# A change to a kernel

A Trainium2 kernel in raw Bass. Each change is traced through the code before it is run; then its result is given, and at the end why.

## The inputs

From the reference program:

~~~python
D_MODEL = 1024
BATCH = 1
SEQ = 256
DEPTH = 1
DEC_BATCH = 8
DEC_SEQ = 4
PAST_LEN = 2048
PAGE_SIZE = 128
SSD_HEAD_DIM = 64
SSD_D_INNER = D_MODEL
SSD_HEADS = SSD_D_INNER // SSD_HEAD_DIM
SSD_GROUPS = 2
SSD_HEADS_PER_GROUP = SSD_HEADS // SSD_GROUPS
SSD_STATE = 128
SSD_CONV = 4
SSD_CHUNK = 128
SSD_CONV_DIM = SSD_D_INNER + 2 * SSD_GROUPS * SSD_STATE
S5_WIDTH = D_MODEL // 2
S5_GROUP_CH = 16
S5_GROUPS = S5_WIDTH // S5_GROUP_CH
S5_STATE = 64
N_BRANCHES = 2
IN_Z = SSD_D_INNER
IN_XBC = SSD_CONV_DIM
IN_DT = SSD_HEADS
IN_U = S5_WIDTH
IN_GATE = N_BRANCHES * D_MODEL
IN_TOTAL = IN_Z + IN_XBC + IN_DT + IN_U + IN_GATE
IN_SPLITS = (IN_Z, IN_Z + IN_XBC, IN_Z + IN_XBC + IN_DT, IN_Z + IN_XBC + IN_DT + IN_U)
N_EXPERTS = 16
N_EXPERT_GROUPS = 4
EXPERTS_PER_GROUP = N_EXPERTS // N_EXPERT_GROUPS
TOP_K = 2
D_EXPERT = 512
EPS = 1e-6
kernel_name = 'hybrid_ssd_s5_moe_step'
~~~

The reference program's inputs, by name, type and shape:

~~~text
x_prompt: float32 [1, 256, 1024]
x_sample: float32 [8, 4, 1024]
state_ssm: float32 [1, 8, 16, 64, 128]
state_conv: float32 [1, 8, 3, 1536]
state_s5_re: float32 [1, 8, 32, 64]
state_s5_im: float32 [1, 8, 32, 64]
c_prompt: float32 [1, 1024]
c_sample: float32 [8, 1024]
w_in: float32 [1, 1024, 5136]
conv_w: float32 [1, 4, 1536]
conv_b: float32 [1, 1536]
dt_bias: float32 [1, 16]
a_log: float32 [1, 16]
d_ssd: float32 [1, 16]
ssd_norm_w: float32 [1, 1024]
w_out_a: float32 [1, 1024, 1024]
s5_a_re: float32 [1, 32, 64]
s5_a_im: float32 [1, 32, 64]
s5_log_dt: float32 [1, 32]
s5_b_re: float32 [1, 32, 64, 16]
s5_b_im: float32 [1, 32, 64, 16]
s5_c_re: float32 [1, 32, 16, 64]
s5_c_im: float32 [1, 32, 16, 64]
s5_d: float32 [1, 512]
w_glu: float32 [1, 512, 2048]
w_out: float32 [1, 1024, 1024]
norm1_w: float32 [1, 1024]
norm2_w: float32 [1, 1024]
w_ada: float32 [1, 1024, 6144]
b_ada: float32 [1, 6144]
w_router: float32 [1024, 16]
b_router: float32 [16]
w1: float32 [1, 16, 1024, 512]
w3: float32 [1, 16, 1024, 512]
w2: float32 [1, 16, 512, 1024]
final_norm_w: float32 [1024]
~~~

## The kernel

This version passes the check below. Parts that the changes do not touch are left out, as marked.

~~~python
from contextlib import ExitStack
import concourse.bass as bass
from concourse import mybir
F32 = mybir.dt.float32
I32 = mybir.dt.int32
ALU = mybir.AluOpType
ACT = mybir.ActivationFunctionType
AX_X = mybir.AxisListType.X
P = 128
BANK = 512
D = 1024
KD = D // P
NBATCH, LSAMP = 8, 4
TP, TS = 256, NBATCH * LSAMP
T = TP + TS
CH = 128
CHUNKS = [(0, 128), (128, 128), (256, 32)]
NC = 1 + NBATCH
H, HD, NS = 16, 64, 128
G = 2
CONV = 4
XBC = D + 2 * G * NS
XT = XBC // P
S5G, S5N, S5C = 32, 64, 16
S5T = S5G * S5N // P
UT = S5G * S5C // P
NE, NG, EPG = 16, 4, 4
FE = 512
FT = FE // P
CAP = 64
PAIRS = NE // 2
MAXPASS = -(-T // CAP)
EPS = 1e-6
IN_XBC, IN_DT, IN_U, IN_GATE = D, D + XBC, D + XBC + H, D + XBC + H + S5G * S5C
TWO_PI = 6.283185307179586
TWO_PI_HI = 6.28125
ROUND = 12582912.0
PI_IN = 3.1415925
BIG = 1e30
SLOT = 4096
NR = 5
MOE_SLOTS = [3, 4, 0, 1, 2, 5]
U_ADA1, U_U, U_XBC, U_Z, U_GATE, U_GLU, U_ADA2, U_OUTA, U_OUT, N_UNITS = 0, 4, 5, 8, 10, 14, 16, 24, 26, 28
def uses(slot):
    return len([n for n in range(N_UNITS) if n % NR == slot])
def ada_unit(i):
    return U_ADA1 + i if i < 4 else U_ADA2 + i - 4
def hybrid_decoder_step(nc, a, o):
    with ExitStack() as ctx:
        def sb(name, cols, dt=F32):
            return ctx.enter_context(nc.sbuf_tensor(name, [P, cols], dt))
        def sem(name):
            return ctx.enter_context(nc.semaphore(name))
        def part(region, off, *shape):
            n = 1
            for s in shape:
                n *= s
            v = region[:, off:off + n]
            if len(shape) == 2:
                return v.rearrange("p (a b) -> p a b", b=shape[1])
            if len(shape) == 3:
                return v.rearrange("p (a b c) -> p a b c", b=shape[1], c=shape[2])
            return v
# ... lines 64 to 73 left out
        zT = part(z_r, 0, KD, T)
# ... lines 75 to 92 left out
        nv, ny, nt = (part(u_r, k * T, T) for k in range(3))
# ... lines 94 to 115 left out
        MT = part(hT_r, 0, 4, T)
        h_out = part(hT_r, 1152, 8, P)
        cT = part(sb("c_features", KD * 32), 0, KD, 32)
        ada_s = part(sb("ada_sum", 512), 0, 512)
        mod = part(sb("modulation", 48 * NC), 0, 48, NC)
        amul = part(sb("norm_scale", KD * NC), 0, KD, NC)
# ... lines 122 to 128 left out
        sel9 = sb("fold_rows", 32)
# ... lines 130 to 158 left out
        ps = ctx.enter_context(nc.psum_tensor("psum", [P, 8, BANK], F32))
        nw1, nw2, ssdw = pc1[:, 0:8], pc1[:, 8:16], pc1[:, 16:24]
        convw = pc1[:, 24:72].rearrange("p (k j) -> p k j", j=XT)
        convb, s5d, fnw, dskip = pc1[:, 72:84], pc1[:, 84:88], pc1[:, 88:96], pc1[:, 96:104]
# ... lines 163 to 170 left out
        dte_pre, q_msk, sm_in, sm_exp = sem("dte_pre"), sem("q_masked"), sem("softmax_in"), sem("softmax_exp")
        sel_one, pos_dn, yo_done = sem("sel_one"), sem("positions_down"), sem("yo_done")
        expd = sem("expanded")
        c_silu, cT_ps, cT_ok = sem("c_silu"), sem("cT_ps"), sem("cT_ok")
# ... lines 175 to 177 left out
        var_ok, rs_ok = sem("var_ok"), sem("rs_ok")
        ada_cp, adaT_ps, mod_ok = sem("ada_cp"), sem("adaT_ps"), sem("mod_ok")
        h_ok = sem("h_ok")
        tile_ps, tile_ev = sem("tile_ps"), sem("tile_ev")
# ... lines 182 to 194 left out
        h0_ps, h0_cp, yo_ps, ss_ps, ss_ok, ss_out = sem("h0_ps"), sem("h0_cp"), sem("yo_ps"), sem("ss_ps"), sem("ss_ok"), sem("ss_out")
        q_ps, q_diff, q_exp, q_mt, q_y, q_yev = sem("q_ps"), sem("q_diff"), sem("q_exp"), sem("q_mt"), sem("q_y"), sem("q_yev")
        bm_ok, ca_ps, yn_ok = sem("bm_ok"), sem("ca_ps"), sem("yn_ok")
        outa_ps, mrg_ok = sem("outa_ps"), sem("merged_ok")
        mix_ps, x1_ok = sem("mix_ps"), sem("x1_ok")
        h2_ok, h2t_ps, h2t_ok = sem("h2_ok"), sem("h2t_ps"), sem("h2t_ok")
        lg_ps, top_ok, pos_ps, route_ok = sem("logits_ps"), sem("top_ok"), sem("pos_ps"), sem("route_ok")
        sel_ok, xe_ps, xe_ok = sem("sel_ok"), sem("xe_ps"), sem("xe_ok")
        w1_ps, w3_ps, act_s, act_ok = sem("w1_ps"), sem("w3_ps"), sem("act_silu"), sem("act_ok")
        aT_ps, aT_ok, pT_ok = sem("aT_ps"), sem("aT_ok"), sem("pT_ok")
        w2_ps, ye_ok, cmb_ps, cmb_ok = sem("w2_ps"), sem("ye_ok"), sem("combine_ps"), sem("combine_ok")
        x2_ok, fin_ok, fin_ps, fin_cp = sem("x2_ok"), sem("fin_ok"), sem("fin_ps"), sem("fin_cp")
        st_conv, st_s5, st_hp, st_y = sem("st_conv"), sem("st_s5"), sem("st_ssm_prompt"), sem("st_y")
        st_hs = [sem("st_ssm_even"), sem("st_ssm_odd")]
        dve_chain, act_chain, pool_chain = sem("dve_chain"), sem("act_chain"), sem("pool_chain")
        def linker(eng, chain):
            n = [0]
            def link(ins):
                n[0] += 1
                ins.then_inc(chain, 1)
                eng.wait_ge(chain, n[0])
            return link
        def ring_tile(slot, k):
            base = ring[:, slot * SLOT:(slot + 1) * SLOT] if slot < NR else mix_r[:, 0:SLOT]
            return base.rearrange("p (k n) -> p k n", k=k)
        def unit_tile(n, k):
            return ring_tile(n % NR, k)
        def sample(v):
            return v.rearrange("p (b l) -> p b l", l=LSAMP)
        h2_tok = part(tok_r, 0, 3, D)
        y_tok = part(tok_r, 0, 3, D)
        yacc = part(xbc_r, 0, KD, T)
        selw = part(xbc_r, KD * T, 3, 2, CAP)
        selw2 = selw.rearrange("p c e s -> p c (e s)")
        selo = part(xbc_r, KD * T + 384, 3, 2, CAP)
        selo2 = selo.rearrange("p c e s -> p c (e s)")
        Xe = part(gate_r, 0, KD, P)
        hs_ = part(gate_r, 1024, FE)
        act_e = part(gate_r, 1536, FE)
        actT = part(gate_r, 2048, FT, P)
        y_e = part(gate_r, 2560, D)
        pT = part(gate_r, 3584, T)
        r_ = part(z_r, 0, 40, 3 * NE)
        score, sel, comb, posm, s_all = (r_[:, k, :].rearrange("p (c e) -> p c e", e=NE) for k in range(5))
        tiles = ([("u", j) for j in range(UT)] + [("x", j) for j in range(XT)]
                 + [("z", j) for j in range(KD)] + [("g", j) for j in range(2 * KD)])
        T_XBC, T_Z, NT = UT, UT + XT, len(tiles)
        def s5_steps(n):
            return [i for i in range(S5T) if (3 * i) // 2 == n]
# ... lines 244 to 270 left out
            def pair_weights(pair, used):
                for r, (w, k) in enumerate((("w1", KD), ("w1", KD), ("w3", KD), ("w3", KD), ("w2", FT), ("w2", FT))):
                    s = MOE_SLOTS[r]
                    sp.wait_ge(unit_used, used(r))
                    src = a[w][0, bass.ds(2 * pair + r % 2, 1), :, :].rearrange("e (k p) n -> p (e k) n", p=P)
                    sp.dma_start(ring_tile(s, k), src).then_inc(landed[s], 16)
            def first_used(r):
                if r == 5:
                    sp.wait_ge(st_hp, 16)
                    for q in range(2):
                        sp.wait_ge(st_hs[q], 16 * KD // 2)
                    return U_OUT
                return max(n for n in range(N_UNITS) if n % NR == MOE_SLOTS[r]) + 1
# ... lines 284 to 300 left out
        def _(pool):
            link = linker(pool, pool_chain)
            g = nc.gpsimd
            def keep(out, in_, pattern, mult, base, op=ALU.is_ge):
                return g.affine_select(out=out, in_=in_, compare_op=op, fill=0.0, base=base,
                                       pattern=pattern, channel_multiplier=mult)
# ... lines 307 to 325 left out
            g.iota(iota[:], [[1, CAP]], base=0, channel_multiplier=0,
                   allow_small_or_imprecise_dtypes=True).then_inc(consts, 1)
            g.iota(keyg[:], [[-1, NG]], base=NG, channel_multiplier=0,
                   allow_small_or_imprecise_dtypes=True).then_inc(consts, 1)
            g.iota(keye[:], [[-1, NE]], base=NE, channel_multiplier=0,
                   allow_small_or_imprecise_dtypes=True).then_inc(consts, 1)
            pool.wait_ge(rot_u, 1)
            wc, ws = [s5c[:, 0, :], s5c[:, 2, :]], [s5c[:, 1, :], s5c[:, 3, :]]
# ... lines 334 to 336 left out
            J = 64
            ta, tb = part(mix_r, off + 2048, S5T, J), part(mix_r, off + 3072, S5T, J)
            while k < TP:
                wcb = wc[lv % 2].unsqueeze(2)
                wsb = ws[lv % 2].unsqueeze(2)
                for j0 in range(0, k, J):
# ... lines 343 to 345 left out
                    A, B = ta[:, :, 0:kk], tb[:, :, 0:kk]
# ... lines 347 to 389 left out
        def _(pe):
            def mm(out, lhsT, rhs, first, last):
                return nc.tensor.matmul(out, lhsT, rhs, start=first, stop=last, skip_group_check=True)
            def tr(out, in_):
                return nc.tensor.transpose(out, in_, ident[0:in_.shape[0], 0:in_.shape[0]])
            def wait_unit(n):
                pe.wait_ge(landed[n % NR], 16 * (n // NR + 1))
# ... lines 397 to 404 left out
            for j in range(KD):
                last = tr(ps[:, 6, j * NC:(j + 1) * NC], c_in[0:NC, j * P:(j + 1) * P])
            last.then_inc(cT_ps, 1)
            pe.wait_ge(ld_state5, 32)
# ... lines 409 to 413 left out
            last.then_inc(cT_ps, 1)
            def square_sum(bank, n, first, last):
                pe.wait_ge(sq_ok, n + 1)
                mm(ps[:, bank, 0:T], ones[:], sq[:, n % 2, :], first, last).then_inc(sq_used, 1)
            def square_sums(bank, tiles_, base):
                for j in range(tiles_):
                    square_sum(bank, base + j, j == 0, j == tiles_ - 1)
            pe.wait_ge(ld_x, 32)
            for j in range(KD):
                if j >= 2:
                    pe.wait_ge(x_ok, j - 1)
                for i, (t0, n) in enumerate(CHUNKS):
                    last = tr(ps[:, j % 2, t0:t0 + n], x_tok[0:n, i, j * P:(j + 1) * P])
                last.then_inc(x_ps, 1)
                if j:
                    square_sum(4, j - 1, j == 1, False)
            square_sum(4, KD - 1, False, True)
            def ada(i):
                n = ada_unit(i)
                w = unit_tile(n, KD)
                wait_unit(n)
                pe.wait_ge(cT_ok, 1)
                if i >= 1:
                    pe.wait_ge(ada_cp, i)
                for r in range(2):
                    for c in range(4):
                        last = mm(ps[32 * c:32 * c + 32, 5, :], cT[:, 4 * r + c, :], w[:, 4 * r + c, :], r == 0, r == 1)
                last.then_inc(unit_used, 1)
            def ada_turn(i):
                pe.wait_ge(ada_cp, i + 1)
                if i >= 1:
                    pe.wait_ge(mod_ok, i)
                for c in range(4):
                    last = mm(ps[:, 6, c * NC:(c + 1) * NC], ada_s[:, c * P:(c + 1) * P], sel9[:, 0:NC], c == 0, c == 3)
                last.then_inc(adaT_ps, 1)
            pe.wait_ge(par_ok, 2)
            for i in range(4):
                ada(i)
                ada_turn(i)
            pe.wait_ge(h_ok, KD)
            def tile(t):
                n = U_U + t // 4
                w = unit_tile(n, KD)
                wait_unit(n)
                if t >= 2:
                    pe.wait_ge(tile_ev, t - 1)
                for k in range(KD):
                    last = mm(ps[:, t % 2, 0:T], w[:, k, (t % 4) * P:(t % 4 + 1) * P], hT[:, k, :], k == 0, k == KD - 1)
                last.then_inc(tile_ps, 1)
                if t % 4 == 3:
                    pe.wait_ge(tile_ps, t + 1)
                    pe.nop().then_inc(unit_used, 1)
            for t in range(T_Z):
                tile(t)
            pe.wait_ge(ld_wdt, 16)
            for i, (t0, n) in enumerate(CHUNKS):
                for k in range(KD):
                    last = mm(ps[0:n, 2, i * H:(i + 1) * H], hT[:, k, t0:t0 + n], w_dt[:, k, :], k == 0, k == KD - 1)
            last.then_inc(dt_ps, 1)
            pe.wait_ge(blk5, 2)
# ... lines 474 to 488 left out
            def s5_in(i):
                a_, r = i // 4, 32 * (i % 4)
                if i < 2:
                    pe.wait_ge(s5w_ok, 4)
                    pe.wait_ge(tail_cp, 1)
                    pe.wait_ge(tile_ev, UT)
                else:
                    pe.wait_ge(s5_xused, i - 1)
                for q in range(2):
                    last = mm(ps[:, 2 + 2 * (i % 2) + q, 0:T], bT[r:r + 32, q, a_, :], uT[r:r + 32, a_, :], True, True)
                last.then_inc(s5_x, 1)
            def s5_out(i):
                a_, r = i // 4, 32 * (i % 4)
                pe.wait_ge(s5_h, i + 1)
                if r == 0 and a_ >= 2:
                    pe.wait_ge(s5_yev, a_ - 1)
                for q in range(2):
                    last = mm(ps[r:r + 32, 6 + a_ % 2, 0:TP], cTs5[:, q, a_, r:r + 32], h5[:, 2 * (i % 2) + q, :], q == 0, q == 1)
                last.then_inc(s5_hused, 1)
            for t in range(T_Z, NT):
# ... lines 509 to 543 left out
            for i, (t0, n) in enumerate(CHUNKS):
                for gr in range(G):
                    o_ = (i % 2) * 256 + gr * n
                    last = mm(ps[0:n, 4 + i // 2, o_:o_ + n], xbcT[:, KD + gr, t0:t0 + n], xbcT[:, KD + G + gr, t0:t0 + n], True, True)
            last.then_inc(cb_ps, 1)
            for i, (t0, n) in enumerate(CHUNKS):
                up, on = (upper, ones) if i < 2 else (supper_r, same_r)
                mm(ps[0:n, 5, 128 + 32 * i:144 + 32 * i], up[0:n, 0:n], da3[0:n, i, :], True, True)
                mm(ps[0:n, 5, 144 + 32 * i:160 + 32 * i], on[0:n, 0:n], da3[0:n, i, :], True, True)
            for hp in range(KD):
                for q in range(2):
                    last = mm(ps[64 * q:64 * q + HD, 5, 256 + hp * TS:256 + (hp + 1) * TS],
                              da3[0:TS, 2, 2 * hp + q:2 * hp + q + 1].to_broadcast([TS, HD]), supper_r[0:TS, :], True, True)
            last.then_inc(acs_ps, 1)
            pe.wait_ge(glu_ev, KD)
# ... lines 559 to 568 left out
            for i in range(2):
# ... lines 570 to 572 left out
                for gr in range(G):
                    last = mm(ps[:, 2 + gr, :], B_tok[:, i, gr * NS:(gr + 1) * NS], Xs[:, i, gr * 512:(gr + 1) * 512], True, True)
                last.then_inc(st_ps, 1)
            for hp in range(KD):
# ... lines 577 to 589 left out
                    pe.wait_ge(bm_ok, 2)
                    pe.wait_ge(xs_ok, 3)
                if hp >= 2:
                    pe.wait_ge(ss_ok, hp - 1)
                for q in range(2):
                    last = mm(ps[:, 2 + 2 * (hp % 2) + q, :], Xs[0:TS, 2, hp * P:(hp + 1) * P], Bm[0:TS, gr, q * 512:(q + 1) * 512], True, True)
                last.then_inc(ss_ps, 1)
                pe.wait_ge(h0_cp, 2 * hp + 2)
                for b in range(NBATCH):
                    last = mm(ps[:, 7, hp * TS + b * LSAMP:hp * TS + (b + 1) * LSAMP], h0T[:, hp % 2, b * NS:(b + 1) * NS],
                              xbcT[:, KD + G + gr, TP + b * LSAMP:TP + (b + 1) * LSAMP], True, True)
                last.then_inc(yo_ps, 1)
            pe.wait_ge(ss_ok, KD)
            for j in range(KD):
                last = tr(ps[:, 2 + j // 4, (j % 4) * P:(j % 4 + 1) * P], hfT[:, j // 4, (j % 4) * P:(j % 4 + 1) * P])
            last.then_inc(hf_ps, 1)
            pe.wait_ge(hf_cp, 1)
            for qd in range(4):
                if qd:
                    pe.wait_ge(q_diff, 3 * qd)
                    pe.wait_ge(q_exp, 3 * qd)
                for i, (t0, n) in enumerate(CHUNKS):
                    for h4 in range(4):
                        h = 4 * qd + h4
                        up = upper if i < 2 else supper_r
                        last = mm(ps[0:(P if i < 2 else TS), (2, 3, 1)[i], h4 * n:(h4 + 1) * n],
                                  da3[0:n, i, h:h + 1].to_broadcast([n, P if i < 2 else TS]), up[0:n, 0:n], True, True)
                last.then_inc(q_ps, 1)
                ada(4 + 2 * qd)
                ada_turn(4 + 2 * qd)
                pe.wait_ge(q_mt, 3 * (qd + 1))
                for h4 in range(4):
                    h = 4 * qd + h4
                    gr, j = h // (H // G), h // 2
                    if h4 % 2 == 0 and j >= 2:
                        pe.wait_ge(q_yev, j - 1)
                    bank = (0, 4)[j % 2]
                    out = ps[64 * (h % 2):64 * (h % 2) + HD, bank, :]
                    xh = slice(h * HD, (h + 1) * HD)
                    mm(out[:, 0:CH], Xdt[:, 0, xh], MT[:, h4, 0:CH], True, True)
                    mm(out[:, CH:TP], Xdt[:, 1, xh], MT[:, h4, CH:TP], True, False)
                    mm(out[:, CH:TP], h1T[:, gr, (h % 8) * HD:(h % 8 + 1) * HD], CTs[:, h4, :], False, True)
                    last = mm(out[:, TP:T], Xdt[0:TS, 2, xh], MT[0:TS, h4, TP:T], True, True)
                    if h4 % 2 == 1:
                        last.then_inc(q_y, 1)
                ada(5 + 2 * qd)
                ada_turn(5 + 2 * qd)
            pe.wait_ge(mod_ok, 12)
            pe.wait_ge(yo_done, 1)
            for gr in range(G):
                square_sums(6 + gr, 4, 8 + 4 * gr)
            def project(unit0, bank, src, banks_ps, freed, src_ok):
                for j in range(KD):
                    n = unit0 + j // 4
                    wait_unit(n)
                    w = unit_tile(n, KD)
                    if j >= 2:
                        pe.wait_ge(freed, j - 1)
                    for k in range(KD):
                        if j == 0:
                            pe.wait_ge(src_ok, k + 1)
                        last = mm(ps[:, bank + j % 2, 0:T], w[:, k, (j % 4) * P:(j % 4 + 1) * P], src[:, k, :], k == 0, k == KD - 1)
                    last.then_inc(banks_ps, 1)
                    if j % 4 == 3:
                        pe.wait_ge(banks_ps, j + 1)
                        pe.nop().then_inc(unit_used, 1)
            project(U_OUTA, 2, zT, outa_ps, mrg_ok, yn_ok)
            project(U_OUT, 0, gates, mix_ps, x1_ok, mrg_ok)
            square_sums(4, KD, 16)
            pe.wait_ge(h2_ok, KD)
            pe.wait_ge(ld_wrt, 16)
            for i, (t0, n) in enumerate(CHUNKS):
                for k in range(KD):
                    last = mm(ps[0:n, 6, i * NE:(i + 1) * NE], hT[:, k, t0:t0 + n], w_rt[:, k, :], k == 0, k == KD - 1)
            last.then_inc(lg_ps, 1)
            for i, (t0, n) in enumerate(CHUNKS):
# ... lines 666 to 672 left out
            for i, (t0, n) in enumerate(CHUNKS):
                for i2 in range(i + 1):
                    m = CHUNKS[i2][1]
                    mm(ps[0:n, 7, i * NE:(i + 1) * NE], (strict if i2 == i else ones)[0:m, 0:n], s_all[0:m, i2, :], i2 == 0, i2 == i)
            for i, (t0, n) in enumerate(CHUNKS):
                last = mm(ps[:, 7, 48:64], ones[0:n, :], s_all[0:n, i, :], i == 0, i == 2)
            last.then_inc(pos_ps, 1)
            def experts(v):
                first = isinstance(v, int)
                def ring_wait(r):
                    s = MOE_SLOTS[r]
                    pe.wait_ge(landed[s], (v + uses(s) + 1) * 16 if s < NR else (v + 1) * 16)
                pe.wait_ge(sel_ok, v + 1)
                if not first:
                    pe.wait_ge(cmb_ok, 8 * v)
                for j in range(KD):
                    for i, (t0, n) in enumerate(CHUNKS):
                        last = mm(ps[:, j // 4, (j % 4) * P:(j % 4 + 1) * P], h2_tok[0:n, i, j * P:(j + 1) * P], selo2[0:n, i, :], i == 0, i == 2)
                last.then_inc(xe_ps, 1)
                for i, (t0, n) in enumerate(CHUNKS):
# ... lines 693 to 695 left out
                for wi, (out, done) in enumerate(((ps[:, 2, :], w1_ps), (ps[:, 3, :], w3_ps))):
                    ring_wait(2 * wi)
                    ring_wait(2 * wi + 1)
                    for k in range(KD):
                        for e in range(2):
                            w = ring_tile(MOE_SLOTS[2 * wi + e], KD)
                            last = mm(out[64 * e:64 * e + 64, :], Xe[:, k, 64 * e:64 * e + 64], w[:, k, :], k == 0, k == KD - 1)
                            if k == KD - 1:
                                last.then_inc(unit_used, 1)
# ... lines 705 to 724 left out
                for j in range(KD):
                    if j >= 2:
                        pe.wait_ge(cmb_ok, 8 * v + (j - 1))
                    mm(ps[:, (7, 4)[j % 2], 0:T], y_e[:, j * P:(j + 1) * P], pT[:, :], True, True).then_inc(cmb_ps, 1)
            pe.wait_ge(h2t_ok, 6)
            pe.wait_ge(route_ok, 1)
# ... lines 731 to 747 left out
        def _(act):
            link = linker(act, act_chain)
            def f(out, in_, func=ACT.Copy, **kw):
                return nc.scalar.activation(out, in_, func, **kw)
            def load(out, in_, s):
                act.dma_start(out, in_).then_inc(s, 16)
# ... lines 754 to 784 left out
            act.wait_ge(ld_c, 32)
            f(c_in[0:NC, :], c_in[0:NC, :], ACT.Silu).then_inc(c_silu, 1)
            n_sq = [0]
            def square(src):
                q = n_sq[0]
                if q >= 2:
                    act.wait_ge(sq_used, q - 1)
                f(sq[:, q % 2, :], src, ACT.Square).then_inc(sq_ok, 1)
                n_sq[0] += 1
# ... lines 794 to 798 left out
            n_rs = [0]
            def rsqrt(v, y):
                n_rs[0] += 1
                act.wait_ge(var_ok, n_rs[0])
                link(f(y, v, ACT.Ln))
                f(y, y, ACT.Exp, scale=-0.5).then_inc(rs_ok, 1)
# ... lines 805 to 813 left out
            def conv_silu(j):
                act.wait_ge(conv_acc, j + 1)
                acc = part(z_r, (j % 2) * 312, 312)
                f(xbcT[:, j, 0:TP], acc[:, 0:TP], ACT.Silu).then_inc(conv_ok, 1)
                f(sample(xbcT[:, j, TP:T]), rows_sample(acc)[:, :, 0:LSAMP], ACT.Silu).then_inc(conv_ok, 1)
            def rows_sample(v):
                n = v.shape[-1] - 259
                if n == 56:
                    return v[:, 259:315].rearrange("p (b l) -> p b l", l=7)
                return bass.AP(v.tensor, v.offset + 259, [list(v.ap[0]), [7, NBATCH], [1, LSAMP]])
# ... lines 824 to 847 left out
            for t, (kind, j) in enumerate(tiles):
# ... lines 849 to 851 left out
                if kind == "z":
                    f(zT[:, j, :], ps[:, t % 2, 0:T], ACT.Silu).then_inc(tile_ev, 1)
                else:
                    if j == KD:
# ... lines 856 to 860 left out
            act.wait_ge(s5f_ps, 1)
            link(f(ada_s[:, 0:256], ps[:, 3, 0:256]))
            f(ada_s[0:S5T, 256:512], ps[0:S5T, 3, 256:512]).then_inc(s5f_cp, 1)
            act.wait_ge(s5f_cp, 1)
            for q, (ns, npr) in enumerate((("s5_re_sample", "s5_re_prompt"), ("s5_im_sample", "s5_im_prompt"))):
                act.dma_start(o[ns][0].rearrange("b (i q) s -> (b i) (q s)", q=2), ada_s[:, q * P:(q + 1) * P]).then_inc(st_s5, 16)
                act.dma_start(o[npr][0, 0].rearrange("(i q) s -> i (q s)", q=2),
                              ada_s[0:S5T, 256 + q * P:256 + (q + 1) * P]).then_inc(st_s5, 16)
            h0_src = a["state_ssm"][0].rearrange("b (j q) p n -> j (q p) b n", q=2)
            h0_dst = o["ssm_sample"][0].rearrange("b (j q) p n -> j (q p) b n", q=2)
            def h0v(j):
                return h0[:, j % 2, :].rearrange("p (b n) -> p b n", n=NS)
# ... lines 873 to 896 left out
                    f(h0T[:, hp % 2, q * 512:(q + 1) * 512], ps[:, q, :]).then_inc(h0_cp, 1)
                if hp >= 1:
                    act.wait_ge(ss_ok, hp)
                    act.dma_start(h0_dst[hp - 1], h0v(hp - 1)).then_inc(st_hs[(hp - 1) % 2], 16)
                if 1 <= hp < KD - 1:
                    act.wait_ge(st_hs[(hp - 1) % 2], 16 * ((hp - 1) // 2 + 1))
                    act.dma_start(h0v(hp + 1), h0_src[hp + 1]).then_inc(ld_h0[(hp + 1) % 2], 16)
            act.wait_ge(ss_ok, KD)
            act.dma_start(h0_dst[KD - 1], h0v(KD - 1)).then_inc(st_hs[1], 16)
            act.wait_ge(hf_ps, 1)
            f(h_out[:, :, :].rearrange("p (a j) n -> p a (j n)", a=2), ps[:, 2:4, :]).then_inc(hf_cp, 1)
            act.wait_ge(hf_cp, 1)
            act.dma_start(o["ssm_prompt"][0, 0].rearrange("(j q) p n -> (q p) j n", q=2), h_out).then_inc(st_hp, 16)
            for qd in range(4):
                act.wait_ge(q_diff, 3 * qd + 3)
                if qd:
                    act.wait_ge(q_y, 2 * qd)
                f(CTs[:, :, :].rearrange("p h q -> p (h q)"), ps[:, 3, :], ACT.Exp).then_inc(q_exp, 1)
                act.wait_ge(q_msk, 2 * qd + 2)
                f(MT[:, :, 0:TP], MT[:, :, 0:TP], ACT.Exp).then_inc(q_exp, 1)
                f(MT[0:TS, :, TP:T], MT[0:TS, :, TP:T], ACT.Exp).then_inc(q_exp, 1)
            for gr in range(G):
                for j in range(4 * gr, 4 * gr + 4):
                    act.wait_ge(q_yev, j + 1)
                    square(zT[:, j, :])
            for gr in range(G):
                rsqrt(nv, ny)
            for j in range(KD):
                act.wait_ge(x1_ok, j + 1)
                square(xT[:, j, :])
            rsqrt(nv, ny)
            for i, (t0, n) in enumerate(CHUNKS):
                for q in range(2):
                    act.wait_ge(h2t_ps, 2 * i + q + 1)
                    f(h2_tok[0:n, i, q * 512:(q + 1) * 512], ps[0:n, q, :]).then_inc(h2t_ok, 1)
            act.wait_ge(sm_in, 1)
            f(score, score, ACT.Exp).then_inc(sm_exp, 1)
            def experts(v):
                act.wait_ge(xe_ps, 2 * v + 1)
                f(Xe[:, :, :].rearrange("p (a j) s -> p a (j s)", a=2), ps[:, 0:2, :]).then_inc(xe_ok, 1)
                act.wait_ge(w1_ps, v + 1)
                f(hs_[:, :], ps[:, 2, :], ACT.Silu).then_inc(act_s, 1)
                act.wait_ge(aT_ps, v + 1)
                f(actT[:, :, :].rearrange("p f s -> p (f s)"), ps[:, 4, :]).then_inc(aT_ok, 1)
                act.wait_ge(w2_ps, v + 1)
                f(y_e[:, :].rearrange("p (a n) -> p a n", a=2), ps[:, 5:7, :]).then_inc(ye_ok, 1)
            act.wait_ge(route_ok, 1)
            experts(0)
# ... lines 945 to 951 left out
            for j in range(KD):
                act.wait_ge(x2_ok, j + 1)
                square(xT[:, j, :])
            rsqrt(nv, ny)
            for i, (t0, n) in enumerate(CHUNKS):
                act.wait_ge(fin_ps, i + 1)
                f(y_tok[0:n, i, :].rearrange("p (a n) -> p a n", a=2), ps[0:n, 0:2, :]).then_inc(fin_cp, 1)
        @block.vector
        def _(dve):
            link = linker(dve, dve_chain)
            v = nc.vector
            def tt(out, x, y, op):
                return v.tensor_tensor(out, x, y, op)
            def ts(out, x, s1, s2, op0, op1=None):
                return v.tensor_scalar(out, x, s1, s2, op0, op1) if op1 is not None else v.tensor_scalar(out, x, s1, s2, op0)
            def stt(out, x, s, y, op0, op1):
                return v.scalar_tensor_tensor(out=out, in0=x, scalar=s, in1=y, op0=op0, op1=op1)
            v.memset(ones[:], 1.0).then_inc(vconsts, 1)
# ... lines 970 to 972 left out
            for c in range(4):
                last = v.tensor_copy(sel9[32 * c:32 * c + 32, :], ident[32 * c:32 * c + 32, 32 * c:32 * c + 32])
            last.then_inc(vconsts, 1)
            v.tensor_reduce(par2[:], par8[:].rearrange("p (q h) -> p q h", q=2), AX_X, ALU.add).then_inc(vconsts, 1)
# ... lines 977 to 986 left out
            dve.wait_ge(cT_ps, 1)
            v.tensor_copy(cT[:, :, 0:NC], ps[:, 6, 0:KD * NC].rearrange("p (k c) -> p k c", c=NC)).then_inc(cT_ok, 1)
            dve.wait_ge(cT_ps, 2)
            link(v.tensor_copy(csT.rearrange("p j k -> p (j k)"), ps[:, 3, 0:XT * 24]))
            dve.wait_ge(x_ps, KD)
            v.tensor_copy(st5_flat, ps[:, 5, 0:256]).then_inc(par_ok, 1)
            C = [s5c[:, k, :] for k in range(24)]
# ... lines 994 to 999 left out
            link(ts(t0_, t0_, -ROUND, None, ALU.add))
            link(stt(r, t0_, -TWO_PI_HI, th, ALU.mult, ALU.add))
            link(stt(r, t0_, -(TWO_PI - TWO_PI_HI), r, ALU.mult, ALU.add))
            link(ts(r, r, PI_IN, -PI_IN, ALU.min, ALU.max))
            link(ts(t1_, r, TWO_PI / 4, -TWO_PI, ALU.is_gt, ALU.mult))
            link(stt(r2, r, TWO_PI / 4, t1_, ALU.add, ALU.add))
            ts(r2, r2, PI_IN, -PI_IN, ALU.min, ALU.max).then_inc(dsc, 1)
            dve.wait_ge(trig, 4)
# ... lines 1008 to 1035 left out
            dve.wait_ge(cT_ps, 1)
            for q, sign in enumerate((1.0, -1.0)):
                for hh in range(2):
                    link(ts(cblk[:, q, :, 64 * hh:64 * hh + 64], c_raw[:, q], par2[:, hh:hh + 1], sign, ALU.mult, ALU.mult))
            v.memset(npf[:, 0:1], 0.0).then_inc(blk5, 2)
            def norm_scale(bank, count, width, vv, y, t, n):
                dve.wait_ge(sq_used, count)
                ts(vv, ps[:, bank, 0:T], 1.0 / width, EPS, ALU.mult, ALU.add).then_inc(var_ok, 1)
                dve.wait_ge(rs_ok, n)
                link(tt(t, vv, y, ALU.mult))
                link(tt(t, t, y, ALU.mult))
                link(ts(t, t, -0.5, 1.5, ALU.mult, ALU.add))
                link(tt(y, y, t, ALU.mult))
            def ada(i):
                dve.wait_ge(unit_used, ada_unit(i) + 1)
                if i >= 1:
                    dve.wait_ge(adaT_ps, i)
                if i == 4:
                    dve.wait_ge(st_s5, 64)
                v.tensor_copy(ada_s[:, :], ps[:, 5, :]).then_inc(ada_cp, 1)
                dve.wait_ge(adaT_ps, i + 1)
                tt(mod[:, 4 * i:4 * i + 4, :], ps[:, 6, 0:4 * NC].rearrange("p (k c) -> p k c", c=NC),
                   b_ada[:, 4 * i:4 * i + 4].unsqueeze(2).to_broadcast([P, 4, NC]), ALU.add).then_inc(mod_ok, 1)
            def per_sequence(col):
                return col.unsqueeze(2).to_broadcast([P, NBATCH, LSAMP])
            def modulate(y, nw, sh, sc, done):
                link(stt(amul, mod[:, sc:sc + KD, :], 1.0, nw.unsqueeze(2).to_broadcast([P, KD, NC]), ALU.add, ALU.mult))
                for j in range(KD):
                    link(tt(hT[:, j, :], xT[:, j, :], y, ALU.mult))
                    hs = sample(hT[:, j, TP:T])
                    link(ts(hT[:, j, 0:TP], hT[:, j, 0:TP], amul[:, j, 0:1], mod[:, sh + j, 0:1], ALU.mult, ALU.add))
                    link(tt(hs, hs, per_sequence(amul[:, j, 1:NC]), ALU.mult))
                    tt(hs, hs, per_sequence(mod[:, sh + j, 1:NC]), ALU.add).then_inc(done, 1)
            norm_scale(4, KD, D, n1v, n1y, n1t, 1)
            for i in range(4):
                ada(i)
            dve.wait_ge(mod_ok, 4)
            modulate(n1y, nw1, 0, 8, h_ok)
            dve.wait_ge(sq_used, KD)
            link(v.memset(rows[:, :, 0:3], 0.0))
            for j in range(XT):
                row = rows[:, j % 2, :]
                acc = part(z_r, (j % 2) * 312, 312)
# ... lines 1079 to 1086 left out
                for k in range(1, CONV):
                    link(stt(acc, row[:, k:k + 312], convw[:, k, j:j + 1], acc, ALU.mult, ALU.add))
                link(v.tensor_copy(tails[:, j, 0:3], row[:, TP:TP + 3]))
                v.tensor_copy(tails[:, j, 3:27].rearrange("p (b k) -> p b k", k=3), srow[:, :, 4:7]).then_inc(conv_acc, 1)
# ... lines 1091 to 1096 left out
            dve.wait_ge(dt_exp, 1)
            link(stt(dt3, dt3, 0.0, dtt, ALU.max, ALU.add))
            stt(da3, dt3, -1.0, alog[:, :].unsqueeze(1).to_broadcast([P, 3, H]), ALU.mult, ALU.mult).then_inc(da_ok, 1)
            for q in range(4):
                dve.wait_ge(s5w_ps, q + 1)
                dst = (bT if q < 2 else cTs5)[:, q % 2]
                v.tensor_copy(dst.rearrange("p j m -> p (j m)"), ps[:, 3 + q, :]).then_inc(s5w_ok, 1)
            dve.wait_ge(rot_ok, 1)
            dve.wait_ge(conv_acc, XT)
            def s5_y_out(j):
                dve.wait_ge(s5_hused, 4 * j + 4)
                stt(uT[:, j, 0:TP], uT[:, j, 0:TP], s5d[:, j:j + 1], ps[:, 6 + j % 2, 0:TP], ALU.mult, ALU.add).then_inc(s5_yev, 1)
            for i in range(S5T):
                q = i % 2
# ... lines 1111 to 1149 left out
            for j in range(UT):
                last = stt(uT[:, j, TP:T], uT[:, j, TP:T], s5d[:, j:j + 1], ps[:, 2, j * TS:(j + 1) * TS], ALU.mult, ALU.add)
            last.then_inc(s5_yev, 1)
            for j in range(KD):
# ... lines 1154 to 1156 left out
            dve.wait_ge(cb_ps, 1)
            for i, (c0, n) in enumerate(CHUNKS):
                if i == 2:
                    dve.wait_ge(acs_ps, 1)
                o_ = (i % 2) * 256
                mask = upper[:, :] if i < 2 else supper_r[0:TS, :]
                tt(CBm[0:n, :, c0:c0 + n], ps[0:n, 4 + i // 2, o_:o_ + 2 * n].rearrange("p (g q) -> p g q", g=G),
                   mask.unsqueeze(1).to_broadcast([n, G, n]), ALU.mult).then_inc(cb_ok, 1)
            dve.wait_ge(acs_ps, 1)
# ... lines 1166 to 1170 left out
            tt(dte[0:TS, 2, :], acs[0:TS, 2, H:2 * H], acs[0:TS, 2, 0:H], ALU.subtract).then_inc(dte_pre, 1)
            for i, (c0, n) in enumerate(CHUNKS):
                dve.wait_ge(xt_ps, i + 1)
                for q in range(2):
# ... lines 1175 to 1181 left out
                link(tt(hf3, h1T[:, gr, :].rearrange("p (h d) -> p h d", d=HD),
                        acs[:, 1, H + 8 * gr:H + 8 * gr + 8].unsqueeze(2).to_broadcast([P, 8, HD]), ALU.mult))
                tt(hfT[:, gr, :], hfT[:, gr, :], ps[:, 2 + gr, :], ALU.add).then_inc(hf_ok, 1)
            for hp in range(KD):
                hv = h0[:, hp % 2, :].rearrange("p (b n) -> p b n", n=NS)
                dve.wait_ge(h0_ps, 2 * hp + 2)
                link(tt(hv, hv, sample(eft[:, hp, :])[:, :, LSAMP - 1:LSAMP].to_broadcast([P, NBATCH, NS]), ALU.mult))
                dve.wait_ge(ss_ps, hp + 1)
                b0 = 2 + 2 * (hp % 2)
                h2v = h0[:, hp % 2, :].rearrange("p (a n) -> p a n", a=2)
                tt(h2v, h2v, ps[:, b0:b0 + 2, :], ALU.add).then_inc(ss_ok, 1)
            dve.wait_ge(yo_ps, KD)
            tt(yoff.rearrange("p j t -> p (j t)"), ps[:, 7, 0:256], eft.rearrange("p j t -> p (j t)"), ALU.mult).then_inc(yo_done, 1)
            dve.wait_ge(yo_done, 1)
            def y_out(j):
                dve.wait_ge(q_y, j + 1)
                if j:
                    dve.wait_ge(q_yev, j)
                link(stt(nt, xbcT[:, j, :], dskip[:, j:j + 1], ps[:, (0, 4)[j % 2], 0:T], ALU.mult, ALU.add))
                link(tt(nt[:, TP:T], nt[:, TP:T], yoff[:, j, :], ALU.add))
                tt(zT[:, j, :], zT[:, j, :], nt, ALU.mult).then_inc(q_yev, 1)
            dve.wait_ge(tile_ev, NT)
            for qd in range(4):
                dve.wait_ge(q_ps, qd + 1)
                if qd:
                    dve.wait_ge(q_y, 2 * qd)
                for i, (c0, n) in enumerate(CHUNKS):
                    tt(MT[0:n, :, c0:c0 + n], ps[0:n, (2, 3, 1)[i], 0:4 * n].rearrange("p (h q) -> p h q", h=4),
                       acs[0:n, i, 4 * qd:4 * qd + 4].unsqueeze(2).to_broadcast([n, 4, n]), ALU.subtract).then_inc(q_diff, 1)
                dve.wait_ge(q_diff, 3 * qd + 3)
                m3 = MT[:, :, 0:TP].rearrange("p h (i q) -> p h i q", i=2)
                tt(m3, m3, upper[:, :].unsqueeze(1).unsqueeze(1).to_broadcast([P, 4, 2, CH]), ALU.mult).then_inc(q_msk, 1)
                ms = MT[0:TS, :, TP:T]
                tt(ms, ms, supper_r[0:TS, :].unsqueeze(1).to_broadcast([TS, 4, TS]), ALU.mult).then_inc(q_msk, 1)
                gr = qd // 2
                dve.wait_ge(q_exp, 3 * qd + 3)
                tt(CTs, CTs, xbcT[:, KD + G + gr, CH:TP].unsqueeze(1).to_broadcast([P, 4, CH]), ALU.mult).then_inc(q_mt, 1)
                tt(MT[:, :, 0:TP], MT[:, :, 0:TP], CBm[:, gr, 0:TP].unsqueeze(1).to_broadcast([P, 4, TP]), ALU.mult).then_inc(q_mt, 1)
                tt(ms, ms, CBm[0:TS, gr, TP:T].unsqueeze(1).to_broadcast([TS, 4, TS]), ALU.mult).then_inc(q_mt, 1)
                ada(4 + 2 * qd)
                y_out(2 * qd)
                y_out(2 * qd + 1)
                ada(5 + 2 * qd)
            for gr in range(G):
                norm_scale(6 + gr, 12 + 4 * gr, 512, nv, ny, nt, 2 + gr)
                for j in range(4 * gr, 4 * gr + 4):
                    last = stt(zT[:, j, :], zT[:, j, :], ssdw[:, j:j + 1], ny, ALU.mult, ALU.mult).then_inc(yn_ok, 1)
                dve.wait_ge(yn_ok, 4 * gr + 4)
            for j in range(KD):
                dve.wait_ge(outa_ps, j + 1)
                link(tt(gates[:, j, :], gates[:, j, :], ps[:, 2 + j % 2, 0:T], ALU.mult))
                tt(gates[:, j, :], gates[:, j, :], gates[:, KD + j, :], ALU.add).then_inc(mrg_ok, 1)
            def residual(j, src, gate, done):
                link(stt(xT[:, j, 0:TP], src[:, 0:TP], mod[:, gate + j, 0:1], xT[:, j, 0:TP], ALU.mult, ALU.add))
                link(tt(sample(nt[:, 0:TS]), sample(src[:, TP:T]), per_sequence(mod[:, gate + j, 1:NC]), ALU.mult))
                tt(xT[:, j, TP:T], xT[:, j, TP:T], nt[:, 0:TS], ALU.add).then_inc(done, 1)
            for j in range(KD):
                dve.wait_ge(mix_ps, j + 1)
                residual(j, ps[:, j % 2, 0:T], 16, x1_ok)
            norm_scale(4, 24, D, nv, ny, nt, 4)
            dve.wait_ge(st_hp, 16)
            modulate(ny, nw2, 24, 32, h2_ok)
            S = [r_[:, k, :].rearrange("p (c e) -> p c e", e=NE) for k in range(40)]
            m3_, g12 = [P, 3, NE], [P, 3 * NG, EPG]
            def col(k):
                return r_[:, k, 0:3]
            def wide(c3):
                return c3.unsqueeze(2).to_broadcast(m3_)
            link(v.memset(score, 0.0))
# ... lines 1251 to 1274 left out
            def first_max(vals, key, m, one):
                n = vals.shape[-1]
                bc = [P, 3, n]
                link(v.tensor_reduce(m, vals, AX_X, ALU.max))
                link(tt(one, vals, m.unsqueeze(2).to_broadcast(bc), ALU.is_equal))
                link(tt(one, one, key.unsqueeze(1).to_broadcast(bc), ALU.mult))
                link(v.tensor_reduce(m, one, AX_X, ALU.max))
                link(tt(one, one, m.unsqueeze(2).to_broadcast(bc), ALU.is_equal))
# ... lines 1283 to 1289 left out
            first_max(msk, keye[:, :], col(5), one1)
            link(stt(msk, one1, -BIG, msk, ALU.mult, ALU.add))
            first_max(msk, keye[:, :], col(5), one2)
            tt(s_all, one1, one2, ALU.add).then_inc(top_ok, 1)
# ... lines 1294 to 1343 left out
            for j in range(KD):
                stt(hT[:, j, :], xT[:, j, :], fnw[:, j:j + 1], ny, ALU.mult, ALU.mult).then_inc(fin_ok, 1)
_OUTS = [("y_prompt", (1, TP, D)), ("y_sample", (NBATCH, LSAMP, D)),
         ("ssm_prompt", (1, 1, H, HD, NS)), ("ssm_sample", (1, NBATCH, H, HD, NS)),
# ... lines 1348 to 1350 left out
def kernel(**inputs):
# ... lines 1352 to 1357 left out
    for name, x in inputs.items():
        x = _np.ascontiguousarray(x)
        arrays[f"in_{name}"] = x
        a[name] = nc.dram_tensor(f"in_{name}", x.shape, _mybir.dt.from_np(x.dtype), kind="ExternalInput").ap()
    for name, shape in _OUTS:
        o[name] = nc.dram_tensor(f"out_{name}", shape, _mybir.dt.float32, kind="ExternalOutput").ap()
# ... lines 1364 to 1367 left out
~~~

## The check

Each version is built for the chip and then run in the instruction-level simulator with its race detector on. The run must end, and the outputs must be finite and agree with the reference within bounds. A version can fail by a data race, a semaphore race, a deadlock, NaN or inf, wrong values, a read of memory that it has not written, or a refusal by the build. The simulator fills memory that was never written with NaN and refuses most reads of bytes that still belong to an earlier tile.

## Change 1, to the kernel above

~~~diff
--- before.py
+++ after.py
@@ -219,6 +219,9 @@
             return base.rearrange("p (k n) -> p k n", k=k)
         def unit_tile(n, k):
             return ring_tile(n % NR, k)
+        def turned(i, c0, c1):
+            bank, at = (6, 0) if i < 4 else (1, P)
+            return ps[:, bank, at + c0 * NC:at + c1 * NC]
         def sample(v):
             return v.rearrange("p (b l) -> p b l", l=LSAMP)
         h2_tok = part(tok_r, 0, 3, D)
@@ -444,7 +447,7 @@
                 if i >= 1:
                     pe.wait_ge(mod_ok, i)
                 for c in range(4):
-                    last = mm(ps[:, 6, c * NC:(c + 1) * NC], ada_s[:, c * P:(c + 1) * P], sel9[:, 0:NC], c == 0, c == 3)
+                    last = mm(turned(i, c, c + 1), ada_s[:, c * P:(c + 1) * P], sel9[:, 0:NC], c == 0, c == 3)
                 last.then_inc(adaT_ps, 1)
             pe.wait_ge(par_ok, 2)
             for i in range(4):
@@ -615,8 +618,9 @@
                         last = mm(ps[0:(P if i < 2 else TS), (2, 3, 1)[i], h4 * n:(h4 + 1) * n],
                                   da3[0:n, i, h:h + 1].to_broadcast([n, P if i < 2 else TS]), up[0:n, 0:n], True, True)
                 last.then_inc(q_ps, 1)
-                ada(4 + 2 * qd)
-                ada_turn(4 + 2 * qd)
+                for i in (4 + 2 * qd, 5 + 2 * qd):
+                    ada(i)
+                    ada_turn(i)
                 pe.wait_ge(q_mt, 3 * (qd + 1))
                 for h4 in range(4):
                     h = 4 * qd + h4
@@ -632,12 +636,11 @@
                     last = mm(out[:, TP:T], Xdt[0:TS, 2, xh], MT[0:TS, h4, TP:T], True, True)
                     if h4 % 2 == 1:
                         last.then_inc(q_y, 1)
-                ada(5 + 2 * qd)
-                ada_turn(5 + 2 * qd)
-            pe.wait_ge(mod_ok, 12)
-            pe.wait_ge(yo_done, 1)
-            for gr in range(G):
-                square_sums(6 + gr, 4, 8 + 4 * gr)
+                if qd:
+                    square_sum(6 + qd // 3, 6 + 2 * qd, qd != 2, False)
+                    square_sum(6 + qd // 3, 7 + 2 * qd, False, qd == 2)
+            square_sum(7, 14, False, False)
+            square_sum(7, 15, False, True)
             def project(unit0, bank, src, banks_ps, freed, src_ok):
                 for j in range(KD):
                     n = unit0 + j // 4
@@ -915,12 +918,15 @@
                 act.wait_ge(q_msk, 2 * qd + 2)
                 f(MT[:, :, 0:TP], MT[:, :, 0:TP], ACT.Exp).then_inc(q_exp, 1)
                 f(MT[0:TS, :, TP:T], MT[0:TS, :, TP:T], ACT.Exp).then_inc(q_exp, 1)
-            for gr in range(G):
-                for j in range(4 * gr, 4 * gr + 4):
-                    act.wait_ge(q_yev, j + 1)
-                    square(zT[:, j, :])
-            for gr in range(G):
-                rsqrt(nv, ny)
+                for j in range(2 * qd - 2, 2 * qd):
+                    if qd:
+                        act.wait_ge(q_yev, j + 1)
+                        square(zT[:, j, :])
+            rsqrt(nv, ny)
+            for j in (6, 7):
+                act.wait_ge(q_yev, j + 1)
+                square(zT[:, j, :])
+            rsqrt(nv, ny)
             for j in range(KD):
                 act.wait_ge(x1_ok, j + 1)
                 square(xT[:, j, :])
@@ -1054,7 +1060,7 @@
                     dve.wait_ge(st_s5, 64)
                 v.tensor_copy(ada_s[:, :], ps[:, 5, :]).then_inc(ada_cp, 1)
                 dve.wait_ge(adaT_ps, i + 1)
-                tt(mod[:, 4 * i:4 * i + 4, :], ps[:, 6, 0:4 * NC].rearrange("p (k c) -> p k c", c=NC),
+                tt(mod[:, 4 * i:4 * i + 4, :], turned(i, 0, 4).rearrange("p (k c) -> p k c", c=NC),
                    b_ada[:, 4 * i:4 * i + 4].unsqueeze(2).to_broadcast([P, 4, NC]), ALU.add).then_inc(mod_ok, 1)
             def per_sequence(col):
                 return col.unsqueeze(2).to_broadcast([P, NBATCH, LSAMP])
@@ -1200,6 +1206,12 @@
                 link(stt(nt, xbcT[:, j, :], dskip[:, j:j + 1], ps[:, (0, 4)[j % 2], 0:T], ALU.mult, ALU.add))
                 link(tt(nt[:, TP:T], nt[:, TP:T], yoff[:, j, :], ALU.add))
                 tt(zT[:, j, :], zT[:, j, :], nt, ALU.mult).then_inc(q_yev, 1)
+            def group_norm(gr):
+                dve.wait_ge(q_yev, 6 + 2 * gr)
+                norm_scale(6 + gr, 12 + 4 * gr, D // G, nv, ny, nt, 2 + gr)
+                for j in range(4 * gr, 4 * gr + 4):
+                    stt(zT[:, j, :], zT[:, j, :], ssdw[:, j:j + 1], ny, ALU.mult, ALU.mult).then_inc(yn_ok, 1)
+                dve.wait_ge(yn_ok, 4 * gr + 4)
             dve.wait_ge(tile_ev, NT)
             for qd in range(4):
                 dve.wait_ge(q_ps, qd + 1)
@@ -1213,20 +1225,18 @@
                 tt(m3, m3, upper[:, :].unsqueeze(1).unsqueeze(1).to_broadcast([P, 4, 2, CH]), ALU.mult).then_inc(q_msk, 1)
                 ms = MT[0:TS, :, TP:T]
                 tt(ms, ms, supper_r[0:TS, :].unsqueeze(1).to_broadcast([TS, 4, TS]), ALU.mult).then_inc(q_msk, 1)
+                ada(4 + 2 * qd)
                 gr = qd // 2
                 dve.wait_ge(q_exp, 3 * qd + 3)
                 tt(CTs, CTs, xbcT[:, KD + G + gr, CH:TP].unsqueeze(1).to_broadcast([P, 4, CH]), ALU.mult).then_inc(q_mt, 1)
                 tt(MT[:, :, 0:TP], MT[:, :, 0:TP], CBm[:, gr, 0:TP].unsqueeze(1).to_broadcast([P, 4, TP]), ALU.mult).then_inc(q_mt, 1)
                 tt(ms, ms, CBm[0:TS, gr, TP:T].unsqueeze(1).to_broadcast([TS, 4, TS]), ALU.mult).then_inc(q_mt, 1)
-                ada(4 + 2 * qd)
+                ada(5 + 2 * qd)
+                if qd == 3:
+                    group_norm(0)
                 y_out(2 * qd)
                 y_out(2 * qd + 1)
-                ada(5 + 2 * qd)
-            for gr in range(G):
-                norm_scale(6 + gr, 12 + 4 * gr, 512, nv, ny, nt, 2 + gr)
-                for j in range(4 * gr, 4 * gr + 4):
-                    last = stt(zT[:, j, :], zT[:, j, :], ssdw[:, j:j + 1], ny, ALU.mult, ALU.mult).then_inc(yn_ok, 1)
-                dve.wait_ge(yn_ok, 4 * gr + 4)
+            group_norm(1)
             for j in range(KD):
                 dve.wait_ge(outa_ps, j + 1)
                 link(tt(gates[:, j, :], gates[:, j, :], ps[:, 2 + j % 2, 0:T], ALU.mult))
~~~

### Trace

1. The diff, hunk by hunk.
 - New `turned(i, c0, c1)`: bank 6 from column 0 for i < 4, otherwise bank 1 from column 128.
 - PE `ada_turn`: output goes to `turned`, 4 × 9 = 36 columns.
 - PE q loop: both `ada`/`ada_turn` pairs now come before the `q_mt` wait.
 - PE: the second pair after the y matmuls, the waits on `mod_ok` 12 and `yo_done`, and the `square_sums` loop go. `square_sum` pairs run at the end of qd 1..3, plus two after the loop (banks 6 and 7, `sq_ok`, `sq_used`).
 - ACT: squares of zT move into the qd loop, and the first `rsqrt` comes before squares 6 and 7.
 - DVE `ada`: reads `turned`.
 - DVE: new `group_norm` (`q_yev`, nv, ny, nt, `yn_ok`).
 - DVE q loop: `ada(4+2qd)` before the `q_exp` wait, `ada(5+2qd)` after the third `q_mt`, `group_norm(0)` at qd = 3, `group_norm(1)` after the loop.

2. Legality of `turned`. For i = 4 it gives columns 128..163 of bank 1, inside 512. DVE takes one PSUM operand and one SBUF operand in that add, so this is legal. `c == 0` starts and clears the bits of bank 1; c = 1..3 write disjoint columns with clear bits and overwrite. The q matmuls of bank 1 are single start-and-stop writes on columns 0..127, partitions 0..31, so clearing costs them nothing.

3. Square counters. Norm 1 used n = 0..7. PE at qd = 1 takes n = 8, 9, start on 8, bank 6 (1//3 = 0). qd = 2 takes 10, 11, no start, stop on 11, bank 6. qd = 3 takes 12, 13, start on 12, bank 7; then 14, 15. ACT squares j = 0,1 at qd 1, 2,3 at qd 2, 4,5 at qd 3, 6,7 afterwards, the same order. At qd = 0 the range is -2..-1 and the `if qd` skips it. `group_norm(0)` waits `sq_used` 12, which covers n = 8..11; `group_norm(1)` waits 16. The counts agree.

4. Does moving `rsqrt` and `group_norm(0)` close a cycle? At qd = 3 DVE waits `q_yev` 6 (its own y_out(5)) and `sq_used` 12, raised by PE at the end of qd = 2 after `sq_ok` 12, which ACT raises at its qd = 2 from `q_yev` 4. ACT then does squares 4 and 5 (`q_yev` 6, `sq_used` 11 and 12) and waits `var_ok` 2; DVE raises it and waits `rs_ok` 2. Squares 6 and 7 follow `q_yev` 7 and 8, from y_out after group_norm(0). PE at qd = 3 waits `q_yev` 5 and 6 for j = 6, 7. No cycle forms.

5. The `ada` exchange. PE `ada(5)` waits `ada_cp` 5, `ada_turn(5)` waits `ada_cp` 6 and `mod_ok` 5. DVE's `ada(4)` waits `adaT_ps` 5, then DVE waits `q_exp` 3 from ACT, which needs only `q_diff` 3 and `q_msk` 2. DVE then runs `ada(5)`. Bank 5 and ada_s stay ordered through `ada_cp` and `adaT_ps`. This closes without a hang.

6. SBUF reuse. `group_norm(0)` writes nt, which y_out(5)'s last op reads; `dve.wait_ge(q_yev, 6)` closes it. zT 0..3 are overwritten after `sq_used` 12, hence after ACT's squares read them. ny is rewritten by ACT only after `var_ok` 3, which DVE raises after `yn_ok` 4. nv and ny sit beside nt in u_r; nt is already used in this loop, and other users of that region are partly left out.

7. Removed waits. `yo_done` guarded bank 7: DVE waits for it before its q loop, and PE's `q_mt` waits follow that loop's DVE work, so n = 12 on bank 7 is ordered. `mod_ok` 12 guarded bank 6, now read by ada only for i < 4, which finished long before. mod's later DVE readers come after many own-engine waits such as `q_yev` 8. Those removals close.

8. Bank 1 is now shared by `(2, 3, 1)[i]` at i = 2 (the q matmul) and by `turned`. First direction: can PE's `ada_turn(4)` write bank 1 while DVE subtracts chunk 2 from it? PE waits `ada_cp` 5, raised on DVE after `dve.wait_ge(q_diff, 3)`. Closed.

9. Between the two turns: `ada_turn(5)` writes bank 1 while DVE may read `turned(4)`. `pe.wait_ge(mod_ok, i)` with i = 5 needs the add of i = 4 complete. Closed.

10. Other direction: can the q matmul of qd = 1 write bank 1 while DVE's add reads `turned(5)` from it? After `ada_turn(5)` raises `adaT_ps` to 6, DVE starts that add, finishing with `mod_ok` 6. PE's waits before the bank-1 matmul: `q_mt` 3, raised on DVE before `ada(5)`, so already met; y matmuls at j = 0, 1 have no wait; no square_sum at qd = 0; `q_diff` 3 and `q_exp` 3, both met before `q_mt` 3. None depends on the add. Nothing waits `mod_ok` 6 until `ada_turn(6)`, which comes after the q matmuls.

11. Middle trip, qd = 1 into 2: the add of i = 7 needs `mod_ok` 8. PE waits `q_yev` 1 and 2 (y_out of the earlier trip), `sq_ok` 9 and 10 (squares of zT 0, 1), then `q_diff` 6 and `q_exp` 6. Again all precede `ada(7)` on DVE. From qd = 2 into 3: `q_yev` 3, 4, `sq_ok` 11, 12, also earlier. The gap stands in three trips.

12. Does it matter when the columns differ (0..127 against 128..163)? The read covers all 128 partitions, the matmul partitions 0..31, so quadrant 0 of bank 1 is common. The Trainium skill (PSUM) states that a TensorE write and a VectorE read in one bank × quadrant collide even at disjoint columns, and asks for guarding by bank × quadrant. The kernel already does so elsewhere: at CBm `if i == 2: dve.wait_ge(acs_ps, 1)` holds a bank-5 read of finished columns until PE's other bank-5 columns are written. In the old code this pair lay in banks 6 and 1 and could not meet.

13. Weighing. Values, counters and progress hold. The one open place is PE's q matmul into bank 1 against DVE's add from bank 1, unordered in three trips. The intervening y matmuls make a real overlap in time less likely, but they are no ordering, and a race detector that tracks banks should report it. The forecast is a PSUM bank conflict, a data race; the remaining doubt is whether the detector counts disjoint columns.

Verdict before the run: it fails with a data race (chance of passing: 17 in 100).

### Result

The version failed with a data race.

~~~text
PsumBankConflict: PSUM bank conflict (core 0): PE WRITE(psum) and the earlier DVE READ(psum) both use PSUM bank 1, partitions 0-31, and nothing orders them: the earlier instruction is DVE instruction #464 and engine PE is only synchronized with DVE instructions through #463.
Prior Instruction I-4382 : DVE TensorTensor wait:S[adaT_ps]>=6 out=[dt.float32@modulation_set+180:[[432, 128], [1, 36]]] in=[dt.float32@psum_set+640:[[4096, 128], [1, 36]], dt.float32@params2_set+20:[[80, 128], [1, 4], [0, 9]]] op=AluOpType.add  update:S[mod_ok]++1
Current Instruction I-1918 :  PE Matmult out=[dt.float32@psum_set+512:[[4096, 32], [1, 32]]] in=[dt.float32@same_upper_set:[[32, 32], [1, 32]], dt.float32@dta_set+36:[[48, 32], [0, 32]]] start_tensor_calc=True stop_tensor_calc=True tile_size=(32, 32) tile_position=(0, 0) 
~~~

## Trying a fix

Steps 10 to 12 found this. I-4382 is DVE's add for i = 5 (`adaT_ps` 6, bank 1 from column 128); I-1918 is PE's `same_upper` matmul at qd = 1. PE is synchronized only through #463. It needs `mod_ok` 4 + 2·qd first.

~~~diff
--- before.py
+++ after.py
@@ -612,4 +612,5 @@
                     pe.wait_ge(q_diff, 3 * qd)
                     pe.wait_ge(q_exp, 3 * qd)
+                    pe.wait_ge(mod_ok, 4 + 2 * qd)
                 for i, (t0, n) in enumerate(CHUNKS):
                     for h4 in range(4):
~~~

The wait asks for 6, 8 and 10, the completed adds of i = 5, 7 and 9, before each later bank-1 q matmul. Those adds need only turns PE has already issued, so no cycle forms, and the next `mod_ok` increment needs a later PE turn. After the loop, `yn_ok` orders `project` on bank 1. The remaining risk is a second fault over nv and ny, whose u_r neighbours are partly left out, now used inside the loop. Chance of passing: 84 in 100.

The patched version passed the check.

The run confirms that this wait removes the reported conflict and that no second fault shows in the simulator; the patched version was not run on a chip. It cures the fault and keeps the change. It gives up overlap of the add with the bank 2 and 3 matmuls; a wait just before chunk 2 should spare that, but was not tried. "need only turns PE has already issued" is false: DVE's `ada(5)` also sits behind ACT's `q_exp` 3.

## Why change 1 failed

By the Trainium skill's PSUM page, a TensorE write overlapping a VectorE read in one bank × quadrant raises an error and mostly corrupts the read, even at disjoint columns. Before the change the turned result lay in bank 6 and the chunk 2 matmul in bank 1, so no wait was needed. On hardware the fault would show whenever the two overlap in time; this version was not run there.

The trace in hindsight. Step 10 decided it: it lists PE's waits after `ada_turn(5)` and finds none that depends on the add. Step 12 supplied the bank × quadrant rule.

Three wordings in step 11 are false. "the add of i = 7 needs `mod_ok` 8": it waits for `adaT_ps` 8 and raises `mod_ok` to 8. "all precede `ada(7)` on DVE": `sq_ok` 9 and 10 are ACT increments, unordered with `ada(7)`; they merely do not depend on it, so the gap stands. "also earlier" is false in the same way for `sq_ok` 11 and 12 against `ada(9)`.

The result settles step 13's doubt: disjoint columns count. The trips into qd = 2 and 3 were not reported; the patched version covers them too. Step 6 left part of u_r's users open as left out; the passing run reported no fault there.

To carry over. When a PSUM result moves to free columns of another bank, list that bank's other users in the same quadrants and check both directions: each read against the TensorE writes before it and after it. The next TensorE write must wait for something that cannot happen before the read has completed, such as the reader's own semaphore or one ordered after it. A semaphore raised by an earlier instruction of the reader's engine does not show that.
